# A change to a kernel

A Trainium2 kernel in Tile. Each change is traced through the code before it is run; then its result is given, and at the end why.

## The reference

~~~python
import numpy as np
def setup_inputs():
    return {
        "x": np.random.randn(8192, 8192).astype(np.float32),
    }
def reference(x: np.ndarray) -> np.ndarray:
    a, b = np.split(x, 2, axis=-1)
    return a * (1 / (1 + np.exp(-b)))
import numpy as _np_drawn
_drawn = setup_inputs
def setup_inputs():
    _np_drawn.random.seed(32211537)
    return _drawn()
~~~

## The kernel

This version passes the check below.

~~~python
from contextlib import ExitStack
import concourse.bass as bass
import concourse.tile as tile
from concourse import mybir
from concourse._compat import with_exitstack
P = 128
R = 2
SLOTS = 2
class _Program:
    def __init__(self, nc, x, out):
        self.nc = nc
        fp32 = mybir.dt.float32
        n_rows, n_cols = x.shape
        self.half = n_cols // 2
        self.n_tiles = n_rows // (P * R)
        self.x = x.rearrange("(n p r) m -> n p (r m)", p=P, r=R)
        self.out = out.rearrange("(n p r) m -> n p (r m)", p=P, r=R)
        self.xs = [nc.alloc_sbuf_tensor(f"x_sb{s}", [P, R * n_cols], fp32).ap() for s in range(SLOTS)]
        self.os = [nc.alloc_sbuf_tensor(f"o_sb{s}", [P, R * self.half], fp32).ap() for s in range(SLOTS)]
        self.loaded = [nc.alloc_semaphore(f"loaded{s}") for s in range(SLOTS)]
        self.ready = [nc.alloc_semaphore(f"ready{s}") for s in range(SLOTS)]
        self.product = nc.alloc_semaphore("product")
        self.sigmoid = nc.alloc_semaphore("sigmoid")
        self.row = nc.alloc_semaphore("row")
        self.arrived = nc.alloc_semaphore("arrived")
        self.last = nc.alloc_semaphore("last")
        self.to_ready, self.stored = [0] * SLOTS, [0] * SLOTS
        self.products = self.sigmoids = self.lasts = 0
        self.done = {}
    def load(self, i, rows=slice(0, R), landed=None):
        s = i % SLOTS
        part = slice(rows.start * 2 * self.half, rows.stop * 2 * self.half)
        ins = self.nc.sync.dma_start(out=self.xs[s][:, part], in_=self.x[i][:, part])
        ins.then_inc(landed or self.loaded[s], 16)
        if i >= SLOTS:
            ins._wait_ge(self.product, self.done[i - SLOTS])
        return ins
    def work(self, i, pieces):
        nc, s = self.nc, i % SLOTS
        rows = self.xs[s].rearrange("p (r h m) -> p r h m", r=R, h=2)
        packed = self.os[s].rearrange("p (r m) -> p r m", r=R)
        waits = []
        for k, (r, c) in enumerate(pieces):
            if i == 0 and c.start == 0:
                self.nudge(r)
            b = rows[:, r, 1, c]
            sig = nc.scalar.activation(out=b, in_=b, func=mybir.ActivationFunctionType.Sigmoid)
            if k == 0:
                sig._wait_ge(self.loaded[s], 16 * (i // SLOTS + 1))
                self.to_ready[s] += 1 + self.stored[s]
                waits.append((self.ready[s], self.to_ready[s]))
                sig.then_inc(self.ready[s], 1)
                self.stored[s] = 0
            else:
                if i == 0 and r.start == 1 and c.start == 0:
                    sig._wait_ge(self.row, 16)
                self.sigmoids += 1
                waits.append((self.sigmoid, self.sigmoids))
                sig.then_inc(self.sigmoid, 1)
        for (r, c), wait in zip(pieces, waits):
            mul = nc.vector.tensor_mul(out=packed[:, r, c], in0=rows[:, r, 0, c], in1=rows[:, r, 1, c])
            mul._wait_ge(*wait)
            mul.then_inc(self.product, 1)
            self.products += 1
        self.done[i] = self.products
    def nudge(self, r):
        lo = r.start * 2 * self.half
        src, dst = self.xs[0][0:16, lo : lo + 8], self.out[0][0:16, lo // 2 : lo // 2 + 8]
        ins = self.nc.scalar.dma_start(out=dst, in_=src).then_inc(self.product, 16)
        ins._wait_ge(self.row if r.start else self.loaded[0], 16)
        self.products += 16
    def store(self, i, lo=0, hi=None, products=None):
        s, final = i % SLOTS, i == self.n_tiles - 1
        hi = R * self.half if hi is None else hi
        queue = self.nc.sync if final else self.nc.scalar
        ins = queue.dma_start(out=self.out[i][:, lo:hi], in_=self.os[s][:, lo:hi])
        ins._wait_ge(self.product, self.done[i] if products is None else products)
        if final:
            self.lasts += 16
            ins.then_inc(self.last, 16)
        else:
            self.stored[s] += 16
            ins.then_inc(self.ready[s], 16)
        return ins
    def trace(self):
        n, half = self.n_tiles, self.half
        whole = [(slice(0, R), slice(0, half))]
        cuts = (0, half // 4, half // 2, half)
        by_row = [(slice(0, 1), slice(0, half))] + [(slice(1, 2), slice(a, b)) for a, b in zip(cuts, cuts[1:])]
        fourths = [(slice(r, r + 1), slice(h * half // 2, (h + 1) * half // 2)) for r in range(R) for h in range(2)]
        self.load(0, slice(1, 2), self.row)
        self.load(1)
        for i in range(n):
            self.work(i, fourths if i == n - 1 else whole if i else by_row)
            if i + SLOTS < n:
                self.load(i + SLOTS)
            if i < n - 1:
                self.store(i)
        for k in range(4):
            self.store(n - 1, k * half // 2, (k + 1) * half // 2, self.products - 3 + k)
    def close(self):
        nc, s = self.nc, (self.n_tiles - 2) % SLOTS
        for engine in (nc.scalar, nc.vector, nc.sync):
            engine.drain().then_inc(self.arrived, 1)
        nc.gpsimd.wait_ge(self.arrived, 3)
        nc.gpsimd.wait_ge(self.ready[s], self.to_ready[s] + self.stored[s])
        ids = sorted(h.num for h in (*self.loaded, *self.ready, self.product, self.sigmoid, self.row, self.arrived))
        assert ids == list(range(ids[0], ids[-1] + 1)) and self.last.num not in ids
        nc.gpsimd.sem_clear(range(ids[0], ids[-1] + 1))
        nc.gpsimd.drain()
        nc.sync.wait_ge(self.last, self.lasts).then_inc(self.last, -self.lasts)
def _launch_early(nc):
    SP = mybir.EngineType.SP
    entry, body = (b.instructions for b in nc.main_func.blocks[:2])
    load = next(i for i in body if i.engine == SP and i.opcode == "DMACopy")
    assert not load.sync_info.on_wait
    body.remove(load)
    where = next(k for k, i in enumerate(entry) if i.engine == SP and i.opcode == "Drain")
    entry.insert(where, load)
@with_exitstack
def kernel_body(
    ctx: ExitStack,
    tc: tile.TileContext,
    x: bass.AP,
    out: bass.AP,
):
    nc = tc.nc
    prog = _Program(nc, x, out)
    tc.info.no_tile_sem_insts.add(prog.load(0, slice(0, 1)).ins.name)
    tc.close()
    tc.compile()
    _launch_early(nc)
    prog.trace()
    prog.close()
_INS = ['x']
_OUTS = [((8192, 4096), 'float32')]
def kernel(**inputs):
    import numpy as _np
    import concourse.bacc as _bacc
    import concourse.tile as _tile
    from concourse import mybir as _mybir
    from concourse.bass_utils import run_bass_kernel_spmd as _run
    nc = _bacc.Bacc("TRN2", target_bir_lowering=False, num_devices=1)
    arrays, args = {}, []
    for name in _INS:
        a = _np.ascontiguousarray(inputs[name])
        if a.dtype.kind in "iu":
            a = a.astype(_np.int64)
        arrays[f"in_{name}_dram"] = a
        args.append(nc.dram_tensor(f"in_{name}_dram", a.shape, _mybir.dt.from_np(a.dtype), kind="ExternalInput").ap())
    for i, (shape, dtype) in enumerate(_OUTS):
        dt = _mybir.dt.from_np(_np.dtype(dtype))
        args.append(nc.dram_tensor(f"out_{i}_dram", shape, dt, kind="ExternalOutput").ap())
    with _tile.TileContext(nc) as tc:
        kernel_body(tc, *args)
    r = _run(nc, [arrays], core_ids=[0])
    got = tuple(r.results[0][f"out_{i}_dram"] for i in range(len(_OUTS)))
    return got[0]
~~~

## The check

Each version is built for the chip and then run in the instruction-level simulator with its race detector on. The run must end, and the outputs must be finite and agree with the reference within bounds. A version can fail by a data race, a semaphore race, a deadlock, NaN or inf, wrong values, a read of memory that it has not written, or a refusal by the build. The simulator fills memory that was never written with NaN and refuses most reads of bytes that still belong to an earlier tile. Tile gives a tile its slot at its first write; tiles of one tag take their slots in the order in which the code first writes them, while other ready work may be reordered; a deadlock over slots is found when the kernel is built.

## Change 1, to the kernel above

~~~diff
--- before.py
+++ after.py
@@ -17,6 +17,7 @@
         self.out = out.rearrange("(n p r) m -> n p (r m)", p=P, r=R)
         self.xs = [nc.alloc_sbuf_tensor(f"x_sb{s}", [P, R * n_cols], fp32).ap() for s in range(SLOTS)]
         self.os = [nc.alloc_sbuf_tensor(f"o_sb{s}", [P, R * self.half], fp32).ap() for s in range(SLOTS)]
+        self.zeros = nc.alloc_sbuf_tensor("zeros", [16, 8], fp32).ap()
         self.loaded = [nc.alloc_semaphore(f"loaded{s}") for s in range(SLOTS)]
         self.ready = [nc.alloc_semaphore(f"ready{s}") for s in range(SLOTS)]
         self.product = nc.alloc_semaphore("product")
@@ -46,7 +47,7 @@
             b = rows[:, r, 1, c]
             sig = nc.scalar.activation(out=b, in_=b, func=mybir.ActivationFunctionType.Sigmoid)
             if k == 0:
-                sig._wait_ge(self.loaded[s], 16 * (i // SLOTS + 1))
+                sig._wait_ge(self.loaded[s], 16 * (i // SLOTS + 1) + (s == 0))
                 self.to_ready[s] += 1 + self.stored[s]
                 waits.append((self.ready[s], self.to_ready[s]))
                 sig.then_inc(self.ready[s], 1)
@@ -64,11 +65,11 @@
             self.products += 1
         self.done[i] = self.products
     def nudge(self, r):
-        lo = r.start * 2 * self.half
-        src, dst = self.xs[0][0:16, lo : lo + 8], self.out[0][0:16, lo // 2 : lo // 2 + 8]
-        ins = self.nc.scalar.dma_start(out=dst, in_=src).then_inc(self.product, 16)
-        ins._wait_ge(self.row if r.start else self.loaded[0], 16)
-        self.products += 16
+        lo = r.start * self.half
+        ins = self.nc.scalar.dma_start(out=self.out[1][0:16, lo : lo + 8], in_=self.zeros)
+        ins.then_inc(self.ready[1], 16)
+        ins._wait_ge(*((self.row, 16) if r.start else (self.loaded[0], 17)))
+        self.stored[1] += 16
     def store(self, i, lo=0, hi=None, products=None):
         s, final = i % SLOTS, i == self.n_tiles - 1
         hi = R * self.half if hi is None else hi
@@ -89,6 +90,7 @@
         by_row = [(slice(0, 1), slice(0, half))] + [(slice(1, 2), slice(a, b)) for a, b in zip(cuts, cuts[1:])]
         fourths = [(slice(r, r + 1), slice(h * half // 2, (h + 1) * half // 2)) for r in range(R) for h in range(2)]
         self.load(0, slice(1, 2), self.row)
+        self.nc.gpsimd.memset(self.zeros, 0.0).then_inc(self.loaded[0], 1)
         self.load(1)
         for i in range(n):
             self.work(i, fourths if i == n - 1 else whole if i else by_row)
~~~

### Trace

1. The diff, hunk by hunk.
 - `__init__`: adds an SBUF tensor `zeros`, [16, 8] fp32, which is 32 bytes on each partition.
 - `work`: the first activation of a tile waits on `loaded[s]` at a value one higher when `s == 0`.
 - `nudge`: the source moves from `xs[0]` to `zeros`, the destination from `out[0]` to `out[1]`, and the increment from `product` to `ready[1]`. The slot-0 wait becomes 17, and the accounting moves from `self.products` to `self.stored[1]`.
 - `trace`: a GpSimd memset of `zeros` adds 1 to `loaded[0]`, placed between two loads.

2. Space and legality. Each `xs` tensor holds 2 × 8192 × 4 = 64 KiB per partition and each `os` tensor 32 KiB, so the four take 192 KiB. Another 32 bytes stays well under the roughly 208 KiB that the Trainium skill calls usable on trn2. A GpSimd memset into SBUF is legal, and a DMA from SBUF to DRAM issued on the scalar queue is legal. Both sides of that DMA are [16, 8] fp32, so there is no cast. `lo = r.start * self.half` gives 0 and 4096, and `out[1]` has 8192 columns, so `lo : lo + 8` is in range.

3. Who writes `zeros` before it is read? Only the memset, which carries `.then_inc(self.loaded[0], 1)`. The first nudge waits with `(self.loaded[0], 17)`. By then `loaded[0]` can receive 16 from the early row-0 load and 1 from the memset. The next source is `load(2)`, which carries `ins._wait_ge(self.product, self.done[i - SLOTS])` and so needs products of tile 0. Those follow the first activation, which itself waits for 17. Hence 17 means all sixteen DMA increments and the memset; neither can stand in for the other.

4. Does the second nudge also follow the memset? Its own wait names only `row` at 16. It sits on the scalar queue behind the first nudge, and the Trainium skill says that a DMA's semaphore wait is made on the issuing sequencer before dispatch. The sequencer therefore passed `loaded[0] >= 17` before it reached the second nudge. The memset is complete for both reads, and nothing writes `zeros` afterwards.

5. The `loaded` counts. For i = 0 the wait is 16 × 1 + 1 = 17. For i = 2 it is 33, against 17 plus 16 from `load(2)`. For i = 30 it is 16 × 16 + 1 = 257, against sixteen loads and the memset. Slot 1 gets no extra: i = 1 waits 16 and i = 31 waits 256, with sixteen full loads. Row 1 of tile 0 counts on `row`, as `self.load(0, slice(1, 2), self.row)` shows, so it adds nothing to `loaded[0]`. All values are reached exactly.

6. The `product` counts with the 16s removed. `work(0)` has four pieces, so `done[0]` = 4, and `load(2)` and `store(0)` wait for 4. Then `done[1]` = 5, and a middle tile i = 15 gives 19. After i = 30 the count is 34, and the last tile brings 38. The four final stores wait for 35, 36, 37 and 38, one for each multiply in order. Only multiplies on the vector engine now increment this semaphore, so a DMA cannot fill a count.

7. Did the removed accounting guard something? The old nudges read `xs[0]`, which is why `load(2)` had to count them; the new ones do not touch `xs[0]`. The old nudges also wrote `out[0]` before `store(0)`; that write is gone too. The first activation still waits on `loaded[0]`, and the row-1 activation keeps its own `sig._wait_ge(self.row, 16)`. No orphaned protection remains.

8. The new destination is the serious question: can zeros land in `out[1]` after `store(1)`? The nudges are traced in `work(0)`, so `stored[1]` becomes 32 before `work(1)`. There `self.to_ready[s] += 1 + self.stored[s]` makes 33, and the multiply of tile 1 waits for `ready[1] >= 33`. Available increments are 16 + 16 from the nudges and 1 from the activation of tile 1: exactly 33. `store(1)` adds its 16 only after `product >= 5`, which needs that multiply. The activation of tile 3 needs `load(3)`, which also waits for 5. Therefore 33 cannot be met without both nudges fully landed, and `store(1)` comes strictly after both writes.

9. Later values on `ready[1]`: after `work(1)` `stored[1]` is reset to 0 and `store(1)` makes it 16, so i = 3 waits for 33 + 17 = 50, supplied by the store and one activation. The pattern continues by 17 each trip up to i = 31. `ready[0]` is unaffected: 1, then 18, then 35.

10. Can the new waits form a cycle? The scalar order is nudge 0, activation of row 0, nudge 1, the row-1 activations, store 0, then tile 1's activation, and so on. Nudge 0 needs a load and the memset; the GpSimd memset waits on nothing printed. Nudge 1 needs the row load. The multiply of tile 1 needs nudges that were issued earlier on scalar, and `store(0)` needs only tile 0's multiplies. No edge points back.

11. The closing clear. n is 32, so `s` = 30 % 2 = 0, and GpSimd waits for `ready[0]` including the store of tile 30. The last `ready[1]` increments, from `store(29)` and tile 31's activation, were waited for by tile 31's first multiply, before the vector drain. The nudge increments were consumed at tile 1. The memset's +1 was observed by the scalar engine at 17, whose drain increments `arrived`. So every increment of `loaded[0]` and `ready[1]` precedes `sem_clear`. No semaphore was added, so the contiguity assertion sees the same set.

12. `_launch_early` picks the first SP DMA in the body before `trace()` is called. The memset is emitted later, on another engine, so it neither changes the pick nor gives it a wait.

13. Weighing. The riskiest new access is the zero write into `out[1]`, which would corrupt the result if it were unordered with `store(1)`. It is closed by `self.stored[1] += 16`, which raises the multiply's wait to 33, followed by the store's wait on `product`. The read of `zeros` is closed by 17. The forecast is a pass; remaining doubt lies in how a mixed count on `loaded[0]` is judged, and step 3 found only one way to meet it.

Verdict before the run: it passes the check (chance of passing: 91 in 100).

### Result

The version passed the check. It also gave the right result on a Trainium2 chip.

## Why change 1 passed

A near version failed with a data race:

~~~text
RaceCondition: Single-core race (core 0)
WRITE(x_sb0) without proper synchronization with prior op READ(x_sb0) that updates ready1 to 16, but this WRITE only waited on ready1 >= 0. Both are SDMA packets (numbered per (queue, engine) ring, over the whole run, in the order their producers registered them): prior is packets on HWDGE queue of Activation (qActDynamicHW) engines 0,1,2,3,4,5,6,7,8,9,10,11,12,13,14,15 (#0 on engine 0); current is packets on HWDGE queue of SP (qSPDynamicHW) engines 0,1,2,3,4,5,6,7,8,9,10,11,12,13,14,15 (#3 on engine 0): different DMA queues, and nothing but a waited semaphore orders packets across queues. Rem [cut]
[cut]
~~~

From that version to this one:

~~~diff
--- before.py
+++ after.py
@@ -18,4 +18,5 @@
         self.xs = [nc.alloc_sbuf_tensor(f"x_sb{s}", [P, R * n_cols], fp32).ap() for s in range(SLOTS)]
         self.os = [nc.alloc_sbuf_tensor(f"o_sb{s}", [P, R * self.half], fp32).ap() for s in range(SLOTS)]
+        self.zeros = nc.alloc_sbuf_tensor("zeros", [16, 8], fp32).ap()
         self.loaded = [nc.alloc_semaphore(f"loaded{s}") for s in range(SLOTS)]
         self.ready = [nc.alloc_semaphore(f"ready{s}") for s in range(SLOTS)]
@@ -47,5 +48,5 @@
             sig = nc.scalar.activation(out=b, in_=b, func=mybir.ActivationFunctionType.Sigmoid)
             if k == 0:
-                sig._wait_ge(self.loaded[s], 16 * (i // SLOTS + 1))
+                sig._wait_ge(self.loaded[s], 16 * (i // SLOTS + 1) + (s == 0))
                 self.to_ready[s] += 1 + self.stored[s]
                 waits.append((self.ready[s], self.to_ready[s]))
@@ -65,8 +66,8 @@
         self.done[i] = self.products
     def nudge(self, r):
-        lo = r.start * 2 * self.half
-        src, dst = self.xs[0][0:16, lo : lo + 8], self.out[1][0:16, lo // 2 : lo // 2 + 8]
-        ins = self.nc.scalar.dma_start(out=dst, in_=src).then_inc(self.ready[1], 16)
-        ins._wait_ge(self.row if r.start else self.loaded[0], 16)
+        lo = r.start * self.half
+        ins = self.nc.scalar.dma_start(out=self.out[1][0:16, lo : lo + 8], in_=self.zeros)
+        ins.then_inc(self.ready[1], 16)
+        ins._wait_ge(*((self.row, 16) if r.start else (self.loaded[0], 17)))
         self.stored[1] += 16
     def store(self, i, lo=0, hi=None, products=None):
@@ -90,4 +91,5 @@
         fourths = [(slice(r, r + 1), slice(h * half // 2, (h + 1) * half // 2)) for r in range(R) for h in range(2)]
         self.load(0, slice(1, 2), self.row)
+        self.nc.gpsimd.memset(self.zeros, 0.0).then_inc(self.loaded[0], 1)
         self.load(1)
         for i in range(n):
~~~

The easiest place to break is the source of the nudge DMA. In the near version it read `self.xs[0]` and counted on `self.ready[1]`, while `load(2)` overwrites `xs[0]` after waiting only on `product`, at `done[0]` = 4. Four multiplies say nothing about a nudge still reading. The message names that pair: READ(x_sb0) "that updates ready1 to 16", and a WRITE that "only waited on ready1 >= 0". The write is likely `load(2)`, #3 on the SP queue after the two row loads and `load(1)`; the read is likely the first nudge, #0 on the Activation queue.

Here `in_=self.zeros` removes the shared buffer. Nothing rewrites `zeros` after the memset, and `(self.loaded[0], 17)` needs all 16 load increments plus the memset's 1.

In the starting kernel the nudges also read `xs[0]`, but counted on `product` with `self.products += 16`, so `done[0]` was 36 and `load(2)` waited for both.

The new write into `out[1]` is held by `self.stored[1] += 16`: tile 1's multiply waits for 16 + 16 + 1 = 33, and `store(1)` waits for that multiply through `product` >= 5.

The deciding rule is the message's: "nothing but a waited semaphore orders packets across queues". The Trainium skill page on DMA likewise leaves the completion semaphore as the ordering.

The trace in hindsight. The forecast was right. Steps 7 and 8 decided it: the first states that the old nudges read `xs[0]` and the new ones do not, the second closes the zero write into `out[1]` at 33. Step 3 closes the read of `zeros` at 17.

Recounted: `product` runs 4, 5, 19, 34, 38; `loaded[0]` is awaited at 17, 33, 257; `ready[1]` at 33, then 50.

The result settles the doubt of step 13: the checker accepts the mixed count of a load and a memset on `loaded[0]`. The chip run gave the right result too, which is one run, not a proof about every schedule.

To carry over. When a DMA's completion count moves to another semaphore, list each later writer of its source buffer and check that it still waits for that count, or that the source is a buffer nobody rewrites; then check that the destination's next writer waits for the new count.
